# A change to a kernel

A Trainium2 kernel in raw Bass. Each change is traced through the code before it is run; then its result is given, and at the end why.

## The inputs

From the reference program:

~~~python
D_MODEL = 1024
BATCH = 1
SEQ = 512
DEPTH = 1
HEAD_DIM = 64
A_Q_HEADS = 8
A_KV_HEADS = 2
A_WINDOW = 128
B_GROUPS = ((128, 1), (512, 4), (2048, 16))
B_HEADS_PER_GROUP = 8
A_WIDTH = A_Q_HEADS * HEAD_DIM
B_WIDTH = B_HEADS_PER_GROUP * HEAD_DIM
N_BRANCHES = 2
N_BUCKETS = 32
MAX_DISTANCE = 1024
REL_HEADS = A_Q_HEADS + len(B_GROUPS) * B_HEADS_PER_GROUP
PROJ_SIZES = (A_WIDTH, A_KV_HEADS * HEAD_DIM, A_KV_HEADS * HEAD_DIM,
              len(B_GROUPS) * B_WIDTH, len(B_GROUPS) * B_WIDTH, len(B_GROUPS) * B_WIDTH,
              A_WIDTH, B_WIDTH, N_BRANCHES * D_MODEL)
IN_WIDTH = sum(PROJ_SIZES)
EPS = 1e-6
NEG_INF = -1e30
DEPTH_2 = 2
D_MIX = D_MODEL
A_HEADS = 4
A_WIDTH_2 = A_HEADS * HEAD_DIM
A_CHUNK = 128
B_HEADS = 8
B_DK = 64
B_DV = 64
B_WIDTH_2 = B_HEADS * B_DV
B_CONV = 4
B_CHUNK = 64
C_HEADS = 4
C_DK = 32
C_DV = 64
C_KEY = C_HEADS * C_DK
C_WIDTH = C_HEADS * C_DV
C_RANK = 16
C_TAU = 16.0
C_CHUNK = 64
D_FF = 2816
EPS_2 = 1e-5
def setup_inputs(seed=0):
    out = dict(first_inputs(seed))
    for name, value in second_inputs(seed + 1).items():
        if name != "x":
            out[name + "_2"] = value
    return out
def setup_inputs(seed=0):
    import zlib
    import numpy as np
    out = dict(_drawn_inputs(seed))
    spreads = {}
    factors = {'norm_gain': 8.0,
     'q_norm_a': 8.0,
     'k_norm_a': 8.0,
     'q_norm_b': 8.0,
     'k_norm_b': 8.0,
     'sink_a': 8.0,
     'b_merge': 8.0,
     'sgu_ln_g_2': 8.0,
     'sgu_ln_b_2': 58.326,
     'sgu_b_2': 3.52,
     'gdn_norm_g_2': 2.719,
     'gla_gate_up_2': 3.661,
     'gla_gate_b_2': 8.0,
     'gla_norm_g_2': 5.053}
    for name, (base, spread) in spreads.items():
        noise = np.random.default_rng([zlib.crc32(name.encode()), seed]).standard_normal(out[name].shape)
        drawn = base * np.exp(spread * noise) if base else spread * noise
        out[name] = jnp.asarray(drawn.astype(out[name].dtype))
    for name, factor in factors.items():
        out[name] = (out[name] * factor).astype(out[name].dtype)
    return out
~~~

## The kernel

This version passes the check below. Parts that the changes do not touch are left out, as marked.

~~~python
# ... lines 1 to 5 stand in the diff
F32 = mybir.dt.float32
F32R = mybir.dt.float32r
ALU = mybir.AluOpType
ACT = mybir.ActivationFunctionType
AXX = mybir.AxisListType.X
P = 128
TOK = 512
D = 1024
KT = D // P
# ... lines 15 to 20 left out
CH = 64
NCH = TOK // CH
PAIRS = 4
# ... lines 24 to 70 left out
def slots():
    steps = [(6, 7), (8, 9), (10, 11)] + [(12 + 3 * i, 13 + 3 * i, 14 + 3 * i) for i in range(13)]
    share, last = {}, {0: -5, 1: -5, 2: -4, 3: -3, 4: -2, 5: -1}
    for n, tiles in enumerate(steps):
        size = [(j, 0.53 if tile_kind(j)[0] == "v" else 1.0) for j in tiles for _ in range(48 if tile_kind(j)[0] == "v" else 24)]
        total = sum(w for _, w in size)
        at = 0.0
# ... lines 78 to 88 left out
def norm_slots():
    at = [-1, -1]
# ... lines 91 to 95 left out
def buckets(rel):
    half, exact, far = 16, 8, 1024
# ... lines 98 to 106 left out
    for g, (mid, step) in enumerate(((255, 1), (255, 1), (127, 1), (127, 4))):
# ... lines 108 to 111 left out
def const_columns():
    at, parts = {}, []
# ... lines 114 to 117 left out
        at[name] = (n, a.shape[1])
# ... lines 119 to 145 left out
CONST_AT, CONSTS = const_columns()
# ... lines 147 to 151 left out
LV_DVE = 4 * 8
PAIR_DVE = 9
SIGNALS = {
    "mean_matrix_set": "1 / D is written",
    "apart_pe": "nobody waits for these three: such an increment stands between a wait and",
    "apart_dve": "an instruction that is to carry no wait of its own",
# ... lines 158 to 216 left out
    "gate_act": "ScalarE: steps of the decay logits, sigmoid of beta",
    "gate_dve": "VectorE: steps of the decay sums",
    "spatial_pool": "GpSimd: masked w, gain, bias",
    "spatial_pe": "mixed tokens of two heads",
    "spatial_std": "root of the variance",
    "spatial_dve": "VectorE: statistics, norm, bias",
# ... lines 223 to 227 left out
    "by_token_ps": "a pair's values, then keys by token in PSUM",
    "by_token_sb": "and in SBUF",
# ... lines 230 to 250 left out
    "tile_done": "the first tile of a chunk of the first block is in PSUM",
# ... lines 252 to 258 left out
    "att_values": "times the values",
    "att_out": "a pair of heads' outputs in SBUF",
    "stat_ps": "maxima, then sums as rows in PSUM",
    "stat_pad": "columns behind the last group's maxima and sums are set",
    "stat_step": "VectorE's steps of the shared maxima, the denominators and the factors",
    "stat_exp": "exponentials of the factors, then of the sink",
    "y_factor": "a pair's factors over its features",
    "y_weighted": "outputs times factors",
    "y_sum": "sums of the dilated groups",
    "y_gated": "gated",
    "y_hi": "hi part",
    "y_lo": "lo part",
    "merge_gate": "sigmoid of a chunk's first tile",
    "merge_step": "gated branches, and their sum",
    "merge_hi": "hi part of the sum",
    "merge_lo": "lo part",
# ... lines 275 to 288 stand in the diff
    "level_t": "T, or its transpose, brought up to date",
    "level_l": "masked L",
    "level_x_less": "X - I of the last level (VectorE)",
    "level_inverse": "the last T's transpose, back in its head's half (ScalarE)",
    "wu_ps": "a pair's -(T beta k exp(gamma))^T, then T beta v in PSUM",
    "w_sb": "the former in SBUF (ScalarE)",
    "u_sb": "the latter in SBUF (VectorE)",
    "rec_state": "the state before a chunk",
# ... lines 297 to 303 left out
def program(nc, stream, pk, sg, consts, bias_consts, rel, p1, x_in, out):
    with ExitStack() as ctx:
# ... lines 306 to 331 left out
        kN = sb("kN", 120, [P, PAIRS, NCH, CH])
        vN = sb("vN", 128, [P, PAIRS, NCH, CH])
        pT = sb("pT", 136, [P, PAIRS, NCH, CH])
        LT = sb("LT", 144, [P, PAIRS, NCH, CH])
        Tm = sb("Tm", 152, [P, PAIRS, NCH, CH])
        TT = sb("TT", 160, [P, PAIRS, NCH, CH])
        tmp = sb("tmp", 168, [P, 6, TOK])
# ... lines 339 to 341 left out
        gN = sb("gN", 192, [P, NCH, PAIRS])
        bN = sb("bN", 192.125, [P, NCH, PAIRS])
        bgN = sb("bgN", 192.25, [P, NCH, PAIRS])
        kdN = sb("kdN", 192.375, [P, NCH, PAIRS])
# ... lines 346 to 370 left out
        ps = nc.alloc_psum_tensor("ps", [P, 8, TOK], F32)
        Xb = qkv[:, 8:12, :].rearrange("p a (c t) -> p a c t", t=CH)
# ... lines 373 to 422 left out
        def chunks(v):
            return v.rearrange("p (c t) -> p c t", t=CH)
# ... lines 425 to 467 left out
        def row_spread(l, pe, g, a, bank):
            nc.tensor.matmul(ps[:, bank, :], sel[32 * a:32 * a + 8, 0, :], tmp[32 * a:32 * a + 8, 0, :], start=True, stop=True).then_inc(s["head_spread"], 1)
        def row_roots(l, act, g):
            act.wait_ge(s["head_ms"], l * GROUPS + g + 1)
            nc.scalar.activation(tmp[:, 0, :], ps[:, 5, :], ACT.Sqrt, scale=64.0, bias=eps_col("eps_l2")).then_inc(s["head_std"], 1)
        def row_reciprocals(l, dve, g):
            dve.wait_ge(s["head_std"], l * GROUPS + g + 1)
            nc.vector.reciprocal(tmp[:, 0, :], tmp[:, 0, :]).then_inc(s["head_rstd"], 1)
# ... lines 476 to 496 left out
        def between(l, pe, j, q):
            te = nc.tensor
            g = j - 8
            at = (j, q)
# ... lines 501 to 506 left out
                pe.sem_inc(s["apart_pe"], 1)
# ... lines 508 to 532 left out
                pe.sem_inc(s["apart_pe"], 1)
# ... lines 534 to 538 left out
                pe.sem_inc(s["apart_pe"], 1)
# ... lines 540 to 561 left out
                pe.sem_inc(s["apart_pe"], 1)
# ... lines 563 to 568 left out
                pe.sem_inc(s["apart_pe"], 1)
# ... lines 570 to 574 left out
                pe.sem_inc(s["apart_pe"], 1)
# ... lines 576 to 596 left out
        def in_products_act(l, act, round_chunk):
            ac = nc.scalar
            into = {IN_AU: (au, ACT.Gelu_apprx_tanh), IN_AV: (av, ACT.Gelu_apprx_tanh), IN_CR: (cr, ACT.Silu)}
            for j in range(IN_Z):
# ... lines 601 to 611 left out
                if c >= 0:
                    for k in range(2):
                        t = 2 * c + k
                        ac.activation(qkv[:, t, :], ps[:, 2 * p + k, :], ACT.Copy, scale=params[:, PK_CONV + 4 * t + 3:PK_CONV + 4 * t + 4]).then_inc(s["conv_first"], 1)
# ... lines 616 to 618 left out
                if j == IN_CR:
                    act.wait_ge(s["gla_dve"], l * 16 + 3)
                    ac.activation(tmp[:, 0, :], bcum[:, :], ACT.Exp, scale=1 / 16).then_inc(s["gla_gate_act"], 1)
                    ac.activation(tmp[:, 1, :], bcum[:, :], ACT.Exp, scale=-1 / 16).then_inc(s["gla_gate_act"], 1)
                    ac.activation(gtA[:, :], chunks(bcum[:, :])[:, :, 63], ACT.Exp, scale=1 / 16).then_inc(s["gla_gate_act"], 1)
                    act.wait_ge(s["gla_dve"], l * 16 + 4)
                    ac.activation(tmp[:, 2, :], tmp[:, 2, :], ACT.Exp, scale=1 / 16).then_inc(s["gla_gate_act"], 1)
# ... lines 626 to 629 left out
                if c == 4:
                    act.wait_ge(s["gla_pe"], l * 4 + 4)
                    for a in range(2):
                        for b in range(2):
                            ac.activation(oA[:, a, :].rearrange("p (t b i) -> p b t i", b=2, i=CH)[:, b], ps[:, 6 + b, 256 * a:256 * a + 256].rearrange("p (t i) -> p t i", i=CH),
                                          ACT.Copy).then_inc(s["gla_out"], 1)
# ... lines 636 to 641 left out
                if c == 1:
                    act.wait_ge(s["gla_pe"], l * 4 + 2)
                    ac.activation(kdA[:, :, :].rearrange("p a b -> p (a b)"), ps[:, 5, :], ACT.Copy).then_inc(s["gla_keys"], 1)
# ... lines 645 to 648 left out
        def gates_act(l, act):
# ... lines 650 to 653 left out
            ac.activation(tmp[32:40, 3, :], rows[32:40, :], ACT.Abs, bias=params[32:40, PK_DT:PK_DT + 1]).then_inc(s["gate_act"], 1)
            act.wait_ge(s["gla_gate_act"], l * 7 + 1)
            ac.activation(la[:, :], la[:, :], ACT.Exp, scale=-1.0).then_inc(s["gla_gate_act"], 1)
            act.wait_ge(s["gate_act"], l * 5 + 1)
            ac.activation(tmp[32:40, 3, :], tmp[32:40, 3, :], ACT.Exp, scale=-1.0).then_inc(s["gate_act"], 1)
# ... lines 659 to 662 left out
            ac.activation(tmp[32:40, 3, :], tmp[32:40, 3, :], ACT.Ln, bias=1.0).then_inc(s["gate_act"], 1)
            ac.activation(decay_sum[0:8, :], rows[0:8, :], ACT.Sigmoid).then_inc(s["gate_act"], 1)
        def in_products_dve(l, dve, rest_chunk):
            ve = nc.vector
            a0 = l * 16
            for j in range(IN_Z):
# ... lines 669 to 689 left out
                if c == 0:
                    dve.wait_ge(s["columns_ps"], l + 1)
                    ve.tensor_copy(gN[:, :, :].rearrange("p a b -> p (a b)"), ps[:, 4, 0:32]).then_inc(s["columns_sb"], 1)
                    ve.tensor_copy(bN[:, :, :].rearrange("p a b -> p (a b)"), ps[:, 5, 0:32]).then_inc(s["columns_sb"], 1)
# ... lines 694 to 734 left out
        def gates_dve(l, dve):
# ... lines 736 to 740 left out
            ve.tensor_tensor(la[:, :], bcum[:, :], la[:, :], ALU.subtract).then_inc(s["gla_dve"], 1)
# ... lines 742 to 744 left out
            ve.tensor_tensor(chunks(tmp[:, 2, :]), chunks(bcum[:, :])[:, :, 63].unsqueeze(2).to_broadcast([P, NCH, CH]), chunks(bcum[:, :]),
                             ALU.subtract).then_inc(s["gla_dve"], 1)
# ... lines 747 to 749 left out
            ve.tensor_tensor(rows[32:40, :], rows[32:40, :], tmp[32:40, 3, :], ALU.add).then_inc(s["gate_dve"], 1)
# ... lines 751 to 754 left out
        def decayed_qk(l, dve):
# ... lines 756 to 758 left out
            ve.scalar_tensor_tensor(out=cqk[:, 0, :], in0=cqk[:, 0, :], scalar=32.0 ** -0.5, in1=tmp[:, 0, :], op0=ALU.mult, op1=ALU.mult).then_inc(s["gla_dve"], 1)
            ve.tensor_tensor(tmp[:, 1, :], tmp[:, 1, :], cqk[:, 1, :], ALU.mult).then_inc(s["gla_dve"], 1)
            dve.wait_ge(s["gla_gate_act"], l * 7 + 7)
            dve.wait_ge(s["gla_dve"], a0 + 6)
            ve.tensor_tensor(cqk[:, 1, :], cqk[:, 1, :], tmp[:, 2, :], ALU.mult).then_inc(s["gla_dve"], 1)
        def spatial_sums(l, dve):
# ... lines 765 to 769 left out
            for t in range(4):
                dve.wait_ge(s["spatial_dve"], g0 + t + 1)
                dve.sem_inc(s["apart_dve"], 1)
                ve.bn_aggr(mv[:, t, :], stat[:, t, :]).then_inc(s["spatial_dve"], 1)
        def spatial_norm(l, dve):
# ... lines 775 to 779 left out
            for t in range(4):
                ve.tensor_scalar(av[:, t, :], av[:, t, :], mv[:, t, 0:1], sgt[:, t:t + 1], ALU.subtract, ALU.mult).then_inc(s["spatial_dve"], 1)
        def spatial_mixed(l, dve):
            ve = nc.vector
            a0 = l * 16
            for a in range(2):
                dve.wait_ge(s["spatial_pe"], l * 2 + a + 1)
                z4 = ps[:, 6 + a, :].rearrange("p (t i) -> p t i", i=P)
                bs = sgp[:, SG_BS + a * P:SG_BS + (a + 1) * P].unsqueeze(1).to_broadcast([P, 4, P])
# ... lines 789 to 791 left out
            dve.wait_ge(s["spatial_done"], l * 2 + 2)
            ve.memset(stA[:, 0, :], 0.0).then_inc(s["spatial_dve"], 1)
        def gla_states(l, dve):
            ve = nc.vector
            a0 = l * 16
            dve.wait_ge(s["gla_pe"], l * 4 + 3)
            for c in range(NCH - 1):
                ve.scalar_tensor_tensor(out=stA[:, c + 1, :], in0=stA[:, c, :], scalar=gtA[:, c:c + 1], in1=ps[:, 6 + c % 2, (c // 2) * CH:(c // 2 + 1) * CH],
# ... lines 800 to 806 stand in the diff
            te = nc.tensor
            d0 = l * PAIR_DVE * PAIRS
            def pair(pr):
                if pr:
                    pe.wait_ge(s["pair_dve"], d0 + (pr - 1) * PAIR_DVE + 5)
                else:
                    pe.wait_ge(s["head_normed"], l * NORMED + 8)
                pe.sem_inc(s["apart_pe"], 1)
                for c in range(NCH):
# ... lines 816 to 818 left out
                if pr:
                    pe.wait_ge(s["pair_act"], l * 8 + pr * 2 - 1)
                    pe.wait_ge(s["pair_dve"], d0 + (pr - 1) * PAIR_DVE + 7)
                else:
                    pe.wait_ge(s["head_normed"], l * NORMED + 10)
                    pe.wait_ge(s["head_std"], l * GROUPS + 3)
                    pe.sem_inc(s["apart_pe"], 1)
                te.matmul(ps[:, 5, :], sel[32:40, pr, :], decay_sum[32:40, :], start=True, stop=True)
                te.matmul(ps[:, 6, :], sel[0:8, pr, :], decay_sum[0:8, :], start=True, stop=True)
                for c in range(NCH):
# ... lines 829 to 832 left out
            def turned(pr):
                pe.wait_ge(s["pair_dve"], d0 + pr * PAIR_DVE + 8)
                pe.sem_inc(s["apart_pe"], 1)
                for c in range(NCH):
                    for b in (0, 64):
                        mm = te.matmul(ps[b:b + 64, TURNED[pr], c * CH:(c + 1) * CH], tmp[b:b + 64, 4 + pr % 2, c * CH:(c + 1) * CH],
                                       C("eye64")[b:b + 64, :], start=True, stop=True)
                mm.then_inc(s["pair_turned"], 1)
            def by_token(src, pr, bank):
                for c in range(NCH):
                    for b in (0, 64):
                        mm = te.matmul(ps[b:b + 64, bank, c * CH:(c + 1) * CH], src[b:b + 64, pr, c * CH:(c + 1) * CH],
                                       C("eye64")[b:b + 64, :], start=True, stop=True)
                mm.then_inc(s["by_token_ps"], 1)
            def first_t_done(pr):
                pe.wait_ge(s["pair_dve"], d0 + (pr + 1) * PAIR_DVE + 3)
# ... lines 849 to 853 left out
            pair(0)
            z_tile(IN_Z, 1)
            pair(1)
# ... lines 857 to 859 left out
            pair(2)
# ... lines 861 to 863 left out
            pe.sem_inc(s["apart_pe"], 1)
# ... lines 865 to 867 left out
            pair(3)
            first_t_done(1)
            turned(2)
            pe.wait_ge(s["by_token_sb"], l * 8 + 1)
            pe.sem_inc(s["apart_pe"], 1)
            by_token(vT, 1, V_BANK[1])
            pe.wait_ge(evac[1], n_evac(l, 1, OFF_IN) + IN_Z // 2 + 1)
            pe.sem_inc(s["apart_pe"], 1)
            for pr in (2, 3):
                by_token(vT, pr, V_BANK[pr])
            for pr, ready in ((0, (s["pair_act"], l * 8 + 7)), (1, (s["pair_dve"], d0 + 3 * PAIR_DVE + 5)), (2, (s["pair_dve"], d0 + 3 * PAIR_DVE + 6)), (3, (s["pair_dve"], d0 + 3 * PAIR_DVE + 7))):
# ... lines 879 to 936 stand in the diff
            pe.sem_inc(s["apart_pe"], 1)
            for pr in range(PAIRS):
                for c in range(NCH):
                    for b in (0, 64):
                        mm = te.matmul(ps[b:b + 64, pr, c * CH:(c + 1) * CH], bk[b:b + 64, pr, c, :], TT[b:b + 64, pr, c, :], start=True, stop=True)
                mm.then_inc(s["wu_ps"], 1)
            for pr in range(PAIRS):
                for c in range(NCH):
                    for b in (0, 64):
                        mm = te.matmul(ps[b:b + 64, 4 + pr, c * CH:(c + 1) * CH], TT[b:b + 64, pr, c, :], vN[b:b + 64, pr, c, :], start=True, stop=True)
# ... lines 947 to 949 left out
            for c in range(NCH):
                st = state[:, c % 2]
                pe.wait_ge(s["rec_state"], l * 9 + c + 1)
                pe.sem_inc(s["apart_pe"], 1)
# ... lines 954 to 956 left out
                if c >= 2:
                    pe.wait_ge(s["rec_out_sb"], l * 8 + c - 1)
                    pe.sem_inc(s["apart_pe"], 1)
# ... lines 960 to 964 left out
                pe.sem_inc(s["apart_pe"], 1)
# ... lines 966 to 972 left out
        def mixer_act(l, act, round_chunk):
            ac = nc.scalar
            d0 = l * PAIR_DVE * PAIRS
            n = c_no(l, OFF_IN)
            def pair(pr):
                late = pr > 0
                act.wait_ge(s["pair_dve"], d0 + pr * PAIR_DVE - late + 2)
                ac.activation(tmp[:, 1, :], ps[:, 5, :], ACT.Exp).then_inc(s["pair_act"], 1)
                act.wait_ge(s["pair_dve"], d0 + pr * PAIR_DVE - late + 3)
                ac.activation(tmp[:, 2, :], tmp[:, 2, :], ACT.Exp).then_inc(s["pair_act"], 1)
            def gate(j):
                p = j % 2
                act.wait_ge(s["chunk_used"], n + j + 1)
                ac.activation(zs[:, 2 * p:2 * p + 2, :], ps[:, 2 * p:2 * p + 2, :], ACT.Silu).then_inc(evac[p], 1)
            def by_token(dst, pr, m, bank):
                act.wait_ge(s["by_token_ps"], l * 8 + m + 1)
# ... lines 989 to 998 stand in the diff
            moved(0)
            pair(1)
            moved(1)
            pair(2)
            by_token(vN, 0, 0, V_BANK[0])
            gate(IN_Z + 1)
            moved(2)
            pair(3)
            mix_hi(l, act, ((0, au[:, 0, :], "spatial_done", 1), (1, au[:, 1, :], "spatial_done", 2), (6, cr[:, 0, :], "gla_done", 1), (7, cr[:, 1, :], "gla_done", 2)))
            for pr in range(1, PAIRS):
                by_token(vN, pr, pr, V_BANK[pr])
            moved(3)
            for pr in range(PAIRS):
                act.wait_ge(s["mixed_lo"], l * 8 + pr + 1)
                by_token(kN, pr, 4 + pr, K_BANK[pr])
            act.wait_ge(s["pair_dve"], d0 + PAIR_DVE * PAIRS)
            ac.activation(gtot[:, :, :], glast[:, :, :], ACT.Exp).then_inc(s["factor_act"], 1)
            ac.activation(egN[:, :, :], gN[:, :, :], ACT.Exp).then_inc(s["factor_act"], 1)
            act.wait_ge(s["factor_dve"], l * 2 + 1)
            ac.activation(kdN[:, :, :], kdN[:, :, :], ACT.Exp).then_inc(s["factor_act"], 1)
# ... lines 1019 to 1032 stand in the diff
                ac.activation(nwT[:, pr, :, :], chunks(ps[:, pr, :]), ACT.Copy, scale=-1.0).then_inc(s["w_sb"], 1)
            for c in range(NCH):
                act.wait_ge(s["rec_out"], l * 8 + c + 1)
                ac.activation(oT[:, :, c * CH:(c + 1) * CH], ps[:, 1 + c % 2, 0:256].rearrange("p (a t) -> p a t", t=CH), ACT.Copy).then_inc(s["rec_out_sb"], 1)
            act.wait_ge(s["rec_out_sb"], l * 8 + 8)
            act.wait_ge(s["rec_state"], l * 9 + 9)
            norm_squares(l, act, 3, [oT[:, pr, :] for pr in range(PAIRS)], 1)
            norm_roots(l, act, 3, 4, 2, 1.0, eps_col("eps2"))
            mix_hi(l, act, [(2 + pr, oT[:, pr, :], "delta_done", pr + 1) for pr in range(PAIRS)])
        def mix_hi(l, act, tiles):
            act.wait_ge(s["chunk_used"], c_no(l, OFF_OUT))
            for k, src, name, n in tiles:
                act.wait_ge(s[name], l * {"spatial_done": 2, "delta_done": 4, "gla_done": 2}[name] + n)
                nc.scalar.activation(xh[:, k, :], src, ACT.Copy).then_inc(s["mixed_hi"], 1)
        def mix_rest(l, pool, tiles, n0):
            for m, (k, src) in enumerate(tiles):
                pool.wait_ge(s["mixed_hi"], l * 8 + n0 + m + 1)
                nc.gpsimd.tensor_tensor(xl[:, k, :], src, xh[:, k, :].bitcast(F32), ALU.subtract).then_inc(s["mixed_lo"], 1)
        def mixer_pool(l, pool):
            gp = nc.gpsimd
            for j in range(IN_Z):
                if j >= 2:
                    rest(pool, c_no(l, OFF_IN) + j + 2, j % 2)
                if j == 2:
                    pool.wait_ge(s["spatial_params_in"], l * 16 + 16)
                    gp.tensor_tensor(sgw, sgw, C("upper128").unsqueeze(1).to_broadcast([P, 4, P]), ALU.mult).then_inc(s["spatial_pool"], 1)
                if j == 6:
                    pool.wait_ge(s["spatial_dve"], l * 16 + 13)
                    gp.tensor_tensor(av[:, :, :], av[:, :, :], sgp[:, SG_G:SG_G + 256].unsqueeze(1).to_broadcast([P, 4, 256]), ALU.mult).then_inc(s["spatial_pool"], 1)
                    pool.wait_ge(s["spatial_pool"], l * 3 + 2)
                    gp.tensor_tensor(av[:, :, :], av[:, :, :], sgp[:, SG_B:SG_B + 256].unsqueeze(1).to_broadcast([P, 4, 256]), ALU.add).then_inc(s["spatial_pool"], 1)
            for pr in range(PAIRS):
                d0 = l * PAIR_DVE * PAIRS + pr * PAIR_DVE
                if pr == 3:
                    mix_rest(l, pool, ((0, au[:, 0, :]), (1, au[:, 1, :]), (6, cr[:, 0, :]), (7, cr[:, 1, :])), 0)
                if pr < 3:
                    pool.wait_ge(s["pair_dve"], d0 + 5)
                    gp.tensor_tensor(pT[:, pr], pT[:, pr], bc(C("upper64")), ALU.mult).then_inc(s["pair_pool"], 1)
                pool.wait_ge(s["pair_moved"], l * PAIRS + pr + 1)
                gp.tensor_tensor(TT[:, pr], bc(C("eye64")), TT[:, pr], ALU.subtract).then_inc(s["pair_pool"], 1)
                if pr == 3:
                    gp.tensor_tensor(pT[:, pr], pT[:, pr], bc(C("upper64")), ALU.mult).then_inc(s["pair_pool"], 1)
            a0 = CONST_AT["upT2"][0]
            def masks(lev):
                for pr in range(PAIRS):
                    pool.wait_ge(s["level_x"], l * 20 + lev * 4 + pr + 1)
                    pool.sem_inc(s["apart_pool"], 1)
                    gp.tensor_tensor(chunks(tmp[:, pr, :]), LT[:, pr], bc(const[:, lev * 64 + a0:lev * 64 + a0 + 64]), ALU.mult).then_inc(s["level_l"], 1)
            def by_token(v, pr):
                return v[:, :, pr].unsqueeze(2).to_broadcast([P, NCH, CH])
            for lev in range(PAIRS):
                if lev:
                    masks(lev)
                else:
                    pool.wait_ge(s["by_token_sb"], l * 8 + 8)
                    pool.wait_ge(s["factor_dve"], l * 2 + 2)
                    pool.wait_ge(s["factor_act"], l * 3 + 3)
                gp.tensor_tensor(bk[:, lev], kN[:, lev], by_token(bgN, lev), ALU.mult).then_inc(s["factored"], 1)
                pool.wait_ge(s["factored"], l * 2 * PAIRS + 2 * lev + 1)
                gp.tensor_tensor(kN[:, lev], kN[:, lev], by_token(kdN, lev), ALU.mult).then_inc(s["factored"], 1)
            masks(PAIRS)
            for j in (IN_Z, IN_Z + 1):
                rest(pool, c_no(l, OFF_IN) + j + 2, j % 2)
            mix_rest(l, pool, [(2 + pr, oT[:, pr, :]) for pr in range(PAIRS)], 4)
        def mixer_dve(l, dve):
            ve = nc.vector
            d0 = l * PAIR_DVE * PAIRS
            def first_t(pr):
                dve.wait_ge(s["pair_turned"], l * 4 + pr + 1)
                ve.tensor_tensor(Tm[:, pr], bc(C("eye64")), chunks(ps[:, TURNED[pr], :]), ALU.subtract).then_inc(s["pair_dve"], 1)
            for pr in range(PAIRS):
                late = pr > 0
                e0 = d0 + pr * PAIR_DVE - late
                a1 = l * 8 + pr * 2
                R, bR, kk, qk = (chunks(ps[:, m, :]) for m in (5, 6, 7, 4))
                def done(n):
                    dve.wait_ge(s["pair_dve"], e0 + n)
                dve.wait_ge(s["pair_ps"], l * 4 + pr + 1)
                ve.tensor_tensor(chunks(tmp[:, 0, :]), R, col(gN[:, :, pr]), ALU.subtract).then_inc(s["pair_dve"], 1)
                ve.tensor_copy(glast[:, :, pr], R[:, :, 63]).then_inc(s["pair_dve"], 1)
# ... lines 1113 to 1115 left out
                ve.tensor_scalar(tmp[:, 2, :], tmp[:, 0, :], 0.0, None, ALU.min).then_inc(s["pair_dve"], 1)
# ... lines 1117 to 1119 left out
                ve.tensor_tensor(qT[:, pr, :], qT[:, pr, :], tmp[:, 1, :], ALU.mult).then_inc(s["pair_dve"], 1)
                dve.wait_ge(s["pair_act"], a1 + 2)
                ve.tensor_tensor(pT[:, pr], qk, chunks(tmp[:, 2, :]), ALU.mult).then_inc(s["pair_dve"], 1)
                ve.tensor_tensor(chunks(tmp[:, 3, :]), chunks(tmp[:, 2, :]), bR, ALU.mult).then_inc(s["pair_dve"], 1)
                done(6 + late)
                ve.tensor_tensor(LT[:, pr], chunks(tmp[:, 3, :]), kk, ALU.mult).then_inc(s["pair_dve"], 1)
                done(7 + late)
                if pr >= 2:
                    dve.wait_ge(s["pair_moved"], l * PAIRS + pr - 1)
                ve.tensor_tensor(chunks(tmp[:, 4 + pr % 2, :]), LT[:, pr], bc(C("upT1")), ALU.mult).then_inc(s["pair_dve"], 1)
# ... lines 1130 to 1133 left out
            first = CONST_AT["upT2"][0]
            def mask(pr):
                dve.wait_ge(s["level_x"], l * 20 + pr + 1)
                ve.tensor_tensor(chunks(tmp[:, pr, :]), LT[:, pr], bc(const[:, first:first + 64]), ALU.mult).then_inc(s["level_l"], 1)
            mask(0)
            mask(1)
            first_t(PAIRS - 1)
            ve.memset(state[:, 0], 0.0).then_inc(s["rec_state"], 1)
            k0 = l * 2
            ve.tensor_tensor(kdN[:, :, :], glast[:, :, :], gN[:, :, :], ALU.subtract).then_inc(s["factor_dve"], 1)
            mask(2)
# ... lines 1145 to 1158 stand in the diff
                dve.wait_ge(s["level_x"], l * 20 + 16 + pr + 5)
                ve.tensor_tensor(Xb[:, pr], chunks(ps[:, pr, :]), bc(C("eye64")), ALU.subtract).then_inc(s["level_x_less"], 1)
            for pr in range(PAIRS):
                dve.wait_ge(s["wu_ps"], l * 8 + 4 + pr + 1)
                ve.tensor_copy(u_own[:, pr, :, :], chunks(ps[:, 4 + pr, :])).then_inc(s["u_sb"], 1)
            dve.wait_ge(s["u_sb"], l * 4 + 4)
            for c in range(NCH):
                dve.wait_ge(s["rec_u"], l * 8 + c + 1)
# ... lines 1167 to 1172 left out
                ve.tensor_tensor(tmp[:, 0, 0:256].rearrange("p (a t) -> p a t", t=CH), state[:, c % 2], gtot[:, c, :].unsqueeze(2).to_broadcast([P, PAIRS, CH]),
# ... lines 1174 to 1176 left out
                ve.tensor_tensor(state[:, (c + 1) % 2], tmp[:, 0, 0:256].rearrange("p (a t) -> p a t", t=CH), ps[:, 3, 0:256].rearrange("p (a t) -> p a t", t=CH),
# ... lines 1178 to 1185 left out
        def own(v, r):
# ... lines 1187 to 1207 left out
        def rest(pool, n, p):
            pool.wait_ge(s["chunk_hi"], n + 1)
            pool.wait_ge(s["chunk_lo"], n)
            nc.gpsimd.tensor_tensor(wl[:, p, :], raw[:, p, :], wh[:, p, :].bitcast(F32), ALU.subtract).then_inc(s["chunk_lo"], 1)
        def block1_pool(pool):
# ... lines 1213 to 1215 left out
            for k in H_POOL:
                pool.wait_ge(s["h_tile_hi"], k + 1)
                gp.tensor_tensor(xl[:, k, :], h_new[:, k % 4, :], xh[:, k, :].bitcast(F32), ALU.subtract).then_inc(s["h_tile_lo"], 1)
# ... lines 1219 to 1243 left out
            for pr in range(PAIRS):
# ... lines 1245 to 1248 left out
                for b in range(2):
                    k = 2 * pr + b
                    pool.wait_ge(s["y_hi"], k + 1)
                    gp.tensor_tensor(yl[:, 4 * b + pr, :], group_out[:, b, pr, :], yh[:, 4 * b + pr, :].bitcast(F32), ALU.subtract).then_inc(s["y_lo"], 1)
            for f in range(4):
                pool.wait_ge(s["merge_hi"], f + 1)
                gp.tensor_tensor(merge_l[:, 2 * f:2 * f + 2, :], merge[:, 4, :, :], merge_h[:, 2 * f:2 * f + 2, :].bitcast(F32), ALU.subtract).then_inc(s["merge_lo"], 1)
            for k in range(KT):
                pool.wait_ge(s["x1_hi"], k + 1)
                gp.tensor_tensor(xl[:, k, :], x[:, k, :], xh[:, k, :].bitcast(F32), ALU.subtract).then_inc(s["x_parts"], 1)
# ... lines 1259 to 1262 left out
        def block1_act(act, round_chunk):
            ac = nc.scalar
            def first_chunk(p):
                act.wait_ge(landed[p], 16)
                ac.activation(wh[:, p, :], raw[:, p, :], ACT.Copy).then_inc(s["chunk_hi"], 1)
# ... lines 1268 to 1277 left out
            for k in range(KT):
                act.wait_ge(s["h_tile"], k + 1)
                ac.activation(xh[:, k, :], h_new[:, k % 4, :], ACT.Copy).then_inc(s["h_tile_hi"], 1)
            first_chunk(1)
            act.wait_ge(s["h_tile_hi"], KT)
            def side(k):
                ac.activation(own(side_h[:, k, :], 4), view(xh[:, k, :].bitcast(F32), 4), ACT.Copy).then_inc(s["side_hi"], 1)
            for k in range(4):
                side(k)
            def copy_out(j):
# ... lines 1288 to 1291 left out
                if kind == "v":
                    w, col = VW[ORDER[a // 4]], v_col(a)
                    ac.activation(vg[:, 2 * t:2 * t + 2, col:col + w], src[:, 0:2 * w].rearrange("p (a b) -> p a b", a=2), ACT.Copy).then_inc(s["tile_copied"], 1)
                elif kind == "z":
                    if a == 6:
                        act.wait_ge(s["qk_normed"], len(QK))
                    ac.activation(gate_tile(a), src, ACT.Copy).then_inc(s["tile_copied"], 1)
                else:
# ... lines 1300 to 1302 left out
                    if kind == "q":
                        ac.activation(back(bsq[:, m % 2, :]), tiled(src, r), ACT.Square).then_inc(s["qk_square"], 1)
                        ac.activation(back(qg[:, q_slot(a), :]), tiled(src, r), ACT.Copy).then_inc(s["tile_copied"], 1)
                    else:
                        ac.activation(own(bsq[:, m % 2, :], r), view(src, r), ACT.Square).then_inc(s["qk_square"], 1)
                        ac.activation(own(kg[:, k_slot(a), :], r), view(src, r), ACT.Copy).then_inc(s["tile_copied"], 1)
# ... lines 1309 to 1313 left out
            for q in range(-2, SLOTS + 3):
# ... lines 1315 to 1328 left out
                if 0 <= q < SLOTS:
                    for u in (2 * q, 2 * q + 1):
                        _, g, h, i = unit(u)
# ... lines 1332 to 1384 left out
        def block1_dve(dve, rest_chunk):
# ... lines 1386 to 1415 left out
            def normed(m):
                kind, a = tile_kind(QK[m])
                first = a < 4
# ... lines 1419 to 1432 left out
            for q in range(SLOTS + 1):
                if q >= 1:
                    for v in (2 * q - 2, 2 * q - 1):
                        _, g, _, i = unit(v)
# ... lines 1437 to 1441 left out
                if q < SLOTS:
# ... lines 1443 to 1450 left out
                    for u in (2 * q, 2 * q + 1):
                        _, g, h, i = unit(u)
# ... lines 1453 to 1465 left out
            def step(n):
# ... lines 1467 to 1533 left out
        def block1_pe(pe):
# ... lines 1535 to 1537 left out
            pe.sem_inc(s["apart_pe"], 1)
# ... lines 1539 to 1624 left out
                pe.sem_inc(s["apart_pe"], 1)
# ... lines 1626 to 1647 left out
            for q in range(SLOTS + 2):
                if q >= 2:
                    two = (2 * q - 4, 2 * q - 3)
                    n, g, _, i = unit(two[0])
# ... lines 1652 to 1666 left out
                if 1 <= q < SLOTS + 1:
# ... lines 1668 to 1670 left out
                    for v in two:
                        _, g, _, i = unit(v)
# ... lines 1673 to 1680 left out
                if q < SLOTS:
                    two = (2 * q, 2 * q + 1)
                    n, g, _, i = unit(two[0])
# ... lines 1684 to 1750 left out
        def _(sp):
# ... lines 1752 to 1767 left out
        def _(pool):
# ... lines 1769 to 1798 left out
        def _(act):
# ... lines 1800 to 1829 left out
            def half(n, h):
                act.wait_ge(landed[1], (n - 1) * 8 + 16)
                act.wait_ge(s["chunk_used"], n - 1)
                c = slice(1024 * h, 1024 * h + 1024)
                op = ac.activation(wh[:, 1, c], raw[:, 1, c], ACT.Copy)
                if h:
                    op.then_inc(s["chunk_hi"], 1)
# ... lines 1837 to 1901 left out
        def _(dve):
# ... lines 1903 to 1993 left out
            dve.sem_inc(s["level_t"], 8)
# ... lines 1995 to 2047 left out
        def _(pe):
# ... lines 2049 to 2056 left out
            def chunk_t(l, off, i, p, cols=256, order=range(KT), ready=None):
                n = c_no(l, off) + i
                pe.wait_ge(s["chunk_lo"], n + 1)
                if ready:
                    for m, k in enumerate(order):
                        ready(k)
                        for j in range(cols // P):
                            cs = slice(k * cols + j * P, k * cols + (j + 1) * P)
# ... lines 2065 to 2179 left out
            def first_two(l, off, ready):
# ... lines 2181 to 2184 left out
                def products(p, k):
                    for j in range(2):
                        c = 256 * k + P * j
                        for a, (w, r) in enumerate(((wh, xh), (wh, xl), (wl, xh))):
                            mm = te.matmul(ps[:, 2 * p + j, :], w[:, p, c:c + P], r[:, k, :], start=(k == 0 and a == 0), stop=(k == KT - 1 and a == 2))
                    if k == KT - 1:
                        mm.then_inc(s["chunk_used"], 1)
# ... lines 2192 to 2200 left out
            pe.sem_inc(s["level_x"], 4)
            pe.sem_inc(s["level_tx"], 4)
# ... lines 2203 to 2212 left out
                pe.sem_inc(s["apart_pe"], 1)
# ... lines 2214 to 2228 left out
                        pe.sem_inc(s["apart_pe"], 1)
# ... lines 2230 to 2274 left out
                pe.sem_inc(s["apart_pe"], 1)
# ... lines 2276 to 2376 left out
~~~

## The check

Each version is built for the chip and then run in the instruction-level simulator with its race detector on. The run must end, and the outputs must be finite and agree with the reference within bounds. A version can fail by a data race, a semaphore race, a deadlock, NaN or inf, wrong values, a read of memory that it has not written, or a refusal by the build. The simulator fills memory that was never written with NaN and refuses most reads of bytes that still belong to an earlier tile.

## Change 1, to the kernel above

~~~diff
--- before.py
+++ after.py
@@ -1,5 +1,5 @@
 from contextlib import ExitStack
-from itertools import chain
+from itertools import chain, zip_longest
 import numpy as np
 import concourse.bass as bass
 from concourse import mybir
@@ -275,14 +275,14 @@
     "x1_hi": "hi part of the block's outcome",
     "pair_ps": "products of a pair",
     "pair_turned": "the first step's entries transposed in PSUM",
-    "pair_moved": "the first step's entries in the other half of the partitions (ScalarE)",
+    "pair_moved": "the first step's entries in the half of T's transpose: own for pair 0, the other for the rest (ScalarE)",
     "pair_dve": "VectorE's steps",
     "pair_act": "ScalarE's",
     "pair_pool": "GpSimd's",
     "factor_act": "exponentials of the factors by token",
     "factor_dve": "factors ahead of their exponentials, beta exp(gamma)",
     "factored": "keys of a pair times factors (GpSimd)",
-    "values_factored": "values of a pair times beta (VectorE)",
+    "values_factored": "values of a pair times beta (ScalarE)",
     "level_x": "X = (L masked) T in PSUM",
     "level_tx": "T X and its transpose in PSUM",
     "level_x_sb": "X in SBUF",
@@ -800,7 +800,7 @@
                                         op0=ALU.mult, op1=ALU.add).then_inc(s["gla_dve"], 1)
                 dve.wait_ge(s["gla_dve"], a0 + 9 + c)
             ve.memset(exp_a[0:1, 1:2], 0.0).then_inc(s["gla_dve"], 1)
-        TURNED = (3, 0, 0, 1)
+        TURNED = (3, 0, 0, 3)
         V_BANK = (1, 1, 2, 3)
         K_BANK = (5, 4, 6, 7)
         def mixer_pe(l, pe, chunk_q, out_early):
@@ -879,58 +879,102 @@
                 pe.wait_ge(*ready)
                 pe.sem_inc(s["apart_pe"], 1)
                 by_token(kT, pr, K_BANK[pr])
-            pe.wait_ge(s["by_token_sb"], l * 8 + 2)
+            pe.wait_ge(s["by_token_sb"], l * 8 + 4)
             turned(3)
+            def half(pr, b):
+                return b if pr == 0 else 64 - b
+            def first(pr):
+                for c in range(NCH):
+                    for b in (0, 64):
+                        o = half(pr, b)
+                        mm = te.matmul(ps[o:o + 64, pr, c * CH:(c + 1) * CH], tmp[b:b + 64, pr, c * CH:(c + 1) * CH],
+                                       Tm[b:b + 64, pr, c, :], start=True, stop=True)
+                    yield
+                mm.then_inc(s["level_x"], 1)
+            def second(pr, a, bank):
+                for c in range(NCH):
+                    for b in (0, 64):
+                        o = half(pr, b)
+                        lt, rt, at = ((TT, Xb, b), (Xb, TT, o))[a]
+                        mm = te.matmul(ps[at:at + 64, bank, c * CH:(c + 1) * CH], lt[o:o + 64, pr, c, :], rt[o:o + 64, pr, c, :], start=True, stop=True)
+                    yield
+                if a or pr == 0:
+                    mm.then_inc(s["level_tx"], 1)
+            def last_product(pr):
+                for c in range(NCH):
+                    for b in (0, 64):
+                        o = half(pr, b)
+                        mm = te.matmul(ps[b:b + 64, 4 + pr, c * CH:(c + 1) * CH], Xb[o:o + 64, pr, c, :], TT[o:o + 64, pr, c, :], start=True, stop=True)
+                    yield
+                mm.then_inc(s["level_tx"], 1)
+            def together(*products):
+                pe.sem_inc(s["apart_pe"], 1)
+                for _ in zip_longest(*products):
+                    pass
+            def masked(lev, pr):
+                pe.wait_ge(s["level_l"], l * 20 + lev * 4 + pr + 1)
+            def up_to_date(lev, n):
+                pe.wait_ge(s["level_t"], l * LV_DVE + lev * 8 + n)
+            def x_copied(lev, pr):
+                pe.wait_ge(s["level_x_sb"], l * 16 + lev * 4 + pr + 1)
+            def factor_ready(pr):
+                pe.wait_ge(s["pair_pool"], l * 2 * PAIRS + (7 if pr == 3 else 2 * pr + 2))
+            def firsts_0_1(lev):
+                masked(lev, 0)
+                masked(lev, 1)
+                up_to_date(lev, 4)
+                together(first(0), first(1))
+            def seconds_3(lev):
+                x_copied(lev, 3)
+                together(second(3, 0, 4), second(3, 1, 3))
+            def rest_of_level(lev, opening):
+                masked(lev, 2)
+                up_to_date(lev, 5)
+                if opening:
+                    factor_ready(0)
+                x_copied(lev, 0)
+                together(second(0, 0, 0), first(2))
+                if opening:
+                    pe.wait_ge(s["by_token_sb"], l * 8 + 6)
+                    factor_ready(1)
+                x_copied(lev, 1)
+                up_to_date(lev, 7)
+                together(second(1, 0, 4), second(1, 1, 5))
+                if opening:
+                    pe.wait_ge(s["pair_dve"], d0 + PAIR_DVE * PAIRS)
+                masked(lev, 3)
+                up_to_date(lev, 8)
+                together(second(0, 1, 1), first(3))
+                if opening:
+                    pe.wait_ge(s["by_token_sb"], l * 8 + 8)
+                    factor_ready(2)
+                x_copied(lev, 2)
+                together(second(2, 0, 6), second(2, 1, 7))
             pe.wait_ge(s["pair_dve"], d0 + PAIR_DVE * PAIRS - 1)
             pe.wait_ge(s["by_token_sb"], l * 8 + 4)
-            pe.sem_inc(s["apart_pe"], 1)
-            def level(lev, last, first=False):
-                for pr in range(PAIRS):
-                    if first and pr == 1:
-                        pe.wait_ge(s["pair_dve"], d0 + PAIR_DVE * PAIRS)
-                    pe.wait_ge(s["level_l"], l * 20 + lev * 4 + pr + 1)
-                    pe.wait_ge(s["level_t"], l * LV_DVE + lev * 8 + 2 * pr + 1)
-                    pe.sem_inc(s["apart_pe"], 1)
-                    for c in range(NCH):
-                        for b in (0, 64):
-                            o = 64 - b
-                            mm = te.matmul(ps[o:o + 64, pr, c * CH:(c + 1) * CH], tmp[b:b + 64, pr, c * CH:(c + 1) * CH],
-                                           Tm[b:b + 64, pr, c, :], start=True, stop=True)
-                    mm.then_inc(s["level_x"], 1)
-                if last:
-                    inverse()
-                    return
-                for pr in range(PAIRS):
-                    if first and pr == 3:
-                        pe.wait_ge(s["pair_pool"], l * 2 * PAIRS + 7)
-                    if pr < 2:
-                        pe.wait_ge(s["by_token_sb"], l * 8 + 6 + 2 * pr)
-                    pe.wait_ge(s["level_x_sb"], l * 16 + lev * 4 + pr + 1)
-                    pe.wait_ge(s["level_t"], l * LV_DVE + lev * 8 + 2 * pr + 6)
-                    pe.sem_inc(s["apart_pe"], 1)
-                    t = 4 + 2 * (pr % 2)
-                    for c in range(NCH):
-                        cs = slice(c * CH, (c + 1) * CH)
-                        for b in (0, 64):
-                            o = 64 - b
-                            te.matmul(ps[b:b + 64, t, cs], TT[o:o + 64, pr, c, :], Xb[o:o + 64, pr, c, :], start=True, stop=True)
-                        for o in (64, 0):
-                            mm = te.matmul(ps[o:o + 64, t + 1, cs], Xb[o:o + 64, pr, c, :], TT[o:o + 64, pr, c, :], start=True, stop=True)
-                    mm.then_inc(s["level_tx"], 1)
-            def inverse():
-                for pr in range(PAIRS):
-                    pe.wait_ge(s["level_x_less"], l * 4 + pr + 1)
-                    pe.wait_ge(s["level_t"], l * LV_DVE + LV_DVE + 5 + pr)
-                    pe.sem_inc(s["apart_pe"], 1)
-                    for c in range(NCH):
-                        for b in (0, 64):
-                            o = 64 - b
-                            mm = te.matmul(ps[b:b + 64, 4 + pr, c * CH:(c + 1) * CH], Xb[o:o + 64, pr, c, :], TT[o:o + 64, pr, c, :], start=True, stop=True)
-                    mm.then_inc(s["level_tx"], 1)
-            level(0, False, True)
+            up_to_date(0, 4)
+            masked(0, 0)
+            together(first(0))
+            masked(0, 1)
+            together(first(1))
+            rest_of_level(0, True)
+            factor_ready(3)
             with pe.Fori(1, 4) as lev:
-                level(lev, False)
-            level(4, True)
+                firsts_0_1(lev)
+                seconds_3(lev - 1)
+                rest_of_level(lev, False)
+            firsts_0_1(4)
+            seconds_3(3)
+            masked(4, 2)
+            up_to_date(4, 5)
+            together(first(2))
+            masked(4, 3)
+            up_to_date(4, 8)
+            pe.wait_ge(s["level_x_less"], l * 4 + 1)
+            together(last_product(0), first(3))
+            for pr in range(1, PAIRS):
+                pe.wait_ge(s["level_x_less"], l * 4 + pr + 1)
+                together(last_product(pr))
             pe.wait_ge(s["level_inverse"], l * 4 + 4)
             pe.wait_ge(s["values_factored"], l * 4 + 4)
             pe.wait_ge(s["factored"], (l + 1) * 2 * PAIRS)
@@ -989,10 +1033,13 @@
                 ac.activation(dst[:, pr], chunks(ps[:, bank, :]), ACT.Copy).then_inc(s["by_token_sb"], 1)
             def moved(pr):
                 act.wait_ge(s["pair_dve"], d0 + (pr + 1) * PAIR_DVE - 1)
-                for b in (0, 64):
-                    o = 64 - b
-                    op = ac.activation(TT[o:o + 64, pr], chunks(tmp[b:b + 64, 4 + pr % 2, :]), ACT.Copy)
-                op.then_inc(s["pair_moved"], 1)
+                if pr == 0:
+                    ac.activation(TT[:, pr], chunks(tmp[:, 4, :]), ACT.Copy).then_inc(s["pair_moved"], 1)
+                else:
+                    for b in (0, 64):
+                        o = 64 - b
+                        op = ac.activation(TT[o:o + 64, pr], chunks(tmp[b:b + 64, 4 + pr % 2, :]), ACT.Copy)
+                    op.then_inc(s["pair_moved"], 1)
             pair(0)
             gate(IN_Z)
             round_chunk(n + IN_Z + 2, 0)
@@ -1019,14 +1066,24 @@
             def level(lev):
                 for pr in range(PAIRS):
                     act.wait_ge(s["level_x"], l * 20 + lev * 4 + pr + 5)
-                    act.wait_ge(s["level_tx"], l * 20 + lev * 4 + pr + 1)
+                    if lev:
+                        act.wait_ge(s["level_tx"], l * 24 + (lev - 1) * 5 + (3, 2, 4, 5)[pr] + 4)
+                    else:
+                        act.wait_ge(s["level_tx"], l * 24 + 4)
                     ac.activation(Xb[:, pr, :, :], chunks(ps[:, pr, :]), ACT.Copy).then_inc(s["level_x_sb"], 1)
+            def values_factored(pr):
+                for c in range(NCH):
+                    op = ac.activation(vN[:, pr, c], vN[:, pr, c], ACT.Copy, scale=bN[:, c, pr:pr + 1])
+                op.then_inc(s["values_factored"], 1)
             level(0)
             round_chunk(n + IN_Z + 3, 1)
-            with act.Fori(1, 4) as lev:
+            act.wait_ge(s["by_token_sb"], l * 8 + 4)
+            for lev in range(1, 4):
                 level(lev)
+                values_factored(lev - 1)
+            values_factored(3)
             for pr in range(PAIRS):
-                act.wait_ge(s["level_tx"], l * 20 + 16 + pr + 5)
+                act.wait_ge(s["level_tx"], l * 24 + 20 + pr + 5)
                 ac.activation(TT[:, pr, :, :], chunks(ps[:, 4 + pr, :]), ACT.Copy, scale=-1.0).then_inc(s["level_inverse"], 1)
             for pr in range(PAIRS):
                 act.wait_ge(s["wu_ps"], l * 8 + pr + 1)
@@ -1145,14 +1202,24 @@
             mask(3)
             dve.wait_ge(s["factor_act"], l * 3 + 2)
             ve.tensor_tensor(bgN[:, :, :], bN[:, :, :], egN[:, :, :], ALU.mult).then_inc(s["factor_dve"], 1)
-            dve.wait_ge(s["by_token_sb"], l * 8 + 4)
-            for pr in range(PAIRS):
-                ve.tensor_tensor(vN[:, pr], vN[:, pr], bN[:, :, pr].unsqueeze(2).to_broadcast([P, NCH, CH]), ALU.mult).then_inc(s["values_factored"], 1)
+            def less(M, pr, bank):
+                ve.tensor_tensor(M[:, pr], M[:, pr], chunks(ps[:, bank, :]), ALU.subtract).then_inc(s["level_t"], 1)
             def level(lev):
-                for pr in range(PAIRS):
-                    dve.wait_ge(s["level_tx"], l * 20 + lev * 4 + pr + 5)
-                    for a, M in enumerate((Tm, TT)):
-                        ve.tensor_tensor(M[:, pr], M[:, pr], chunks(ps[:, 4 + 2 * (pr % 2) + a, :]), ALU.subtract).then_inc(s["level_t"], 1)
+                def products(n):
+                    dve.wait_ge(s["level_tx"], l * 24 + lev * 5 + n + 4)
+                products(1)
+                less(Tm, 0, 0)
+                products(2)
+                less(Tm, 1, 4)
+                less(TT, 1, 5)
+                products(3)
+                less(TT, 0, 1)
+                products(4)
+                less(Tm, 2, 6)
+                less(TT, 2, 7)
+                products(5)
+                less(Tm, 3, 4)
+                less(TT, 3, 3)
             with dve.Fori(0, 4) as lev:
                 level(lev)
             for pr in range(PAIRS):
~~~

### Trace

1. The hunks in order.
 - Import: `zip_longest` is added.
 - Comments: `pair_moved` and `values_factored` are reworded.
 - `TURNED`: pair 3's transpose moves from PSUM bank 1 to bank 3.
 - PE: `turned(3)` waits for `by_token_sb` 4. The level code is rewritten: pair 0 works in its own half, some products are interleaved, banks are 0/1 (pair 0), 4/5 (1), 6/7 (2), 4/3 (3), with five `level_tx` increments per level.
 - ACT `moved`: pair 0 is one full-width copy. `level`: new `level_tx` thresholds; values times beta on ACT; the Fori is unrolled.
 - DVE: the value products and one wait leave; the subtractions are reordered to match the PE.

2. Do the `level_tx` counts agree? The PE starts it with `pe.sem_inc(s["level_tx"], 4)`. `if a or pr == 0` gives, in issue order: `second(0,0,0)` 1, `second(1,1,5)` 2, `second(0,1,1)` 3, `second(2,1,7)` 4, `second(3,1,3)` 5. Four levels give 20 and `last_product` gives 4, so 24 per layer. DVE waits `l * 24 + lev * 5 + n + 4`: level 0 asks 5 to 9, level 3 asks 20 to 24. ACT's final wait, `l * 24 + 20 + pr + 5`, asks 25 to 28, exactly the last products. `second(1,0,4)` carries no increment, but the matmul that does is later, and the Trainium skill's TensorE page states that matmuls complete in program order.

3. Does a generator attach its increment to the right matmul? The ninth `next` of each runs the code after its loop, and each has its own `mm`. `together(second(0,0,0), first(2))` thus puts `level_tx` on bank 0's last matmul and `level_x` on bank 2's. `zip_longest` finishes both. The `level_x` order remains pairs 0, 1, 2, 3, so 20 per layer, as `masks` and ACT count.

4. Do the `level_t` thresholds fit? DVE starts it at 8. Its order per level is Tm0, Tm1, TT1, TT0, Tm2, TT2, Tm3, TT3. `up_to_date(lev, n)` asks `lev * 8 + n`, the nth subtraction of level lev-1. At level 1, n=4 (value 12) covers Tm0, Tm1, TT1 and TT0; 5 covers Tm2; 7 covers Tm3; 8 covers TT3. Level 0 asks at most 8, already there. Level 4 asks 36 and 40; the fourth level ends at 40. Each `first` or `second` reads T matrices at or below its wait.

5. PSUM banks in a middle level, lev=2.
 - `first(0)`, `first(1)` write banks 0 and 1. Their last readers are `less(Tm, 0, 0)` and `less(TT, 0, 1)`, numbers 1 and 4: `up_to_date(lev, 4)` covers both.
 - `seconds_3(1)` writes 4 and 3. Bank 4's reader `less(Tm, 1, 4)` is number 2, covered; bank 3's X is covered by `x_copied(lev, 3)`.
 - `second(0,0,0)` follows `x_copied(lev, 0)`. `first(2)` into bank 2 follows the preceding level's `x_copied(lev, 2)`.
 - `second(1, ...)` uses 4/5: `less(Tm, 3, 4)` is number 7, awaited; bank 5's was number 3.
 - `second(0,1,1)` follows X1's copy. `first(3)` uses bank 3: `less(TT, 3, 3)` is number 8, awaited.
 - `second(2, ...)` uses 6/7, numbers 5 and 6, below 8.
 No bank has a PE write beside another engine's read.

6. The opening level and bank 3. `turned(3)` overwrites V_BANK[3]; ACT's fourth `by_token_sb` is vN of pair 3, so 4 is the right value. DVE reads bank 3 in `first_t(3)`, the 36th `pair_dve`; `first(3)` follows the wait for `d0 + PAIR_DVE * PAIRS`. Tm0 to Tm2 are needed first: e0 for pair 3 is d0+26 and its nine steps end at 35, which is awaited; the placement of `first_t(2)` among them is in left-out lines but is consistent with `late`. Bank 1 had vN0 and vN1, bank 2 vN2: both below 4. Bank 0's pair-2 transpose ends with `first_t(2)`. Keys: banks 5 and 4 need `by_token_sb` 6, banks 6 and 7 need 8; both are awaited.

7. Is TT ready in level 0? Pool's `pair_pool` sequence puts TT0 to TT3 at 2, 4, 6, 7. `factor_ready` asks `2 * pr + 2`, or 7 for pair 3, and each precedes that pair's first `second`. `factor_ready(3)` stands before the loop that opens `seconds_3(0)`.

8. Does pair 0's own half stay consistent? `moved(0)` copies `tmp[:, 4, :]` straight into TT; it waits for step 8, the write of that slot. `half(0, b)` is b, so `first(0)` puts X in half b, ACT copies it across equal partitions, `second` reads TT and Xb there, and both results land at b, beside Tm0 and TT0. For pair 1, a=0 lands at b and a=1 at o, as Tm and TT need. `last_product` lands at b in every pair. In each matmul both operands start at the same partition. Could different row tiles collide in a bank and quadrant, which the PSUM page warns of? Each product sends its two row tiles to different halves, partners use different banks, and successive uses with different mappings are separated by waits (bank 3: `first(3)` then `second(3,1,3)` by `x_copied`, and `second(3,1,3)` then the next level's `first(3)` by `up_to_date(lev, 8)`).

9. Xb reuse. ACT overwrites Xb[pr] after `(lev - 1) * 5 + (3, 2, 4, 5)[pr] + 4`: exactly the last `second` of pairs 0, 1, 2, 3. Level 0 asks `l * 24 + 4`, the total of the preceding layers. DVE's `level_x_less` writes Xb only after `products(5)` of level 3, so all readers have finished.

10. The values on ACT. vN's copies are waited for by `by_token_sb` at `l * 8 + 4`. The new operand `bN[:, c, pr:pr+1]` is a [P,1] scale, the form used by `params[:, ...]` in the convolution. bN was written by DVE in `in_products_dve`, long before the `pair_dve` values ACT has awaited. One increment per pair sits on the eighth op; ScalarE is strict FIFO. PE waits for `values_factored` 4 before reading vN, which also orders next layer's writes to bN through `wu_ps`. The products are the same as before. The removed DVE wait guarded only the removed products; DVE's later PSUM reads follow `level_tx`.

11. Can the delayed `seconds_3` form a cycle? `firsts_0_1(1)` needs DVE number 4, which needs `level_tx` 3 of level 0, issued earlier, and pool masks needing level 0's `first`, also issued. `seconds_3(0)` needs ACT's last copy of level 0. `rest_of_level(1)` then needs numbers 5, 7 and 8, all from products already issued. ACT level 1, pair 3 needs increment 5, issued before `first(3)`. At the end `last_product(0)` needs `level_x_less` 1, which needs level 4's `first(0)` and DVE's `products(5)`: both precede it. DVE's fourth `level_x_less` needs `first(3)`, issued beside `last_product(0)` with no wait on it. No cycle.

12. Last banks: `last_product` writes 4 to 7 after `up_to_date(4, 8)`, which frees all four. `first(3)` and DVE's reads of banks 0 to 2 are in different banks. The `wu_ps` matmuls follow four `level_inverse` and, through `last_product(3)`, four `level_x_less`.

13. Nothing found stands. The riskiest new access is pair 3's product in banks 4 and 3, delayed across the level boundary; `up_to_date(lev, 4)`, `x_copied(lev, 3)` and the later waits for 7 and 8 close it. The residual risk lies in left-out lines, such as the register form of `lev - 1` or other users of these banks. The forecast is a pass.

Verdict before the run: it passes the check (chance of passing: 88 in 100).

### Result

The version passed the check. It also gave the right result on a Trainium2 chip.

## Why change 1 passed

A near version failed with a data race:

~~~text
RaceCondition: Single-core race (core 0)
READ(Tm_71) without proper synchronization with prior op WRITE(Tm_71) which is DVE instruction #841, but this READ is only synchronized with DVE instructions through #840.
Prior Instruction I-4882 : DVE TensorTensor wait:S[level_tx]>=R[DVE_tmp_4879] out=[dt.float32@Tm_71_set+1024:[[2048, 128], [1, 512]]] in=[dt.float32@Tm_71_set+1024:[[2048, 128], [1, 512]], dt.float32@ps_set+3072:[[4096, 128], [1, 512]]] op=AluOpType.subtract  update:S[level_t]++1
[cut]
~~~

From that version to this one:

~~~diff
--- before.py
+++ after.py
@@ -967,4 +967,5 @@
             seconds_3(3)
             masked(4, 2)
+            up_to_date(4, 5)
             together(first(2))
             masked(4, 3)
~~~

The easiest place to break was the peeled last level, where `first(2)` has `Tm` of pair 2 as its moving operand. `less(Tm, 2, 6)` is the fifth `level_t` increment of a level. With the start value 8, the fourth level's is 8 + 24 + 5 = 37, and `up_to_date(4, 5)` asks exactly `4 * 8 + 5` = 37.

The near version lacked only that line. Its strongest earlier wait was `up_to_date(4, 4)`, value 36, reached by `less(TT, 0, 1)`. The message fits: the write is a subtract at `Tm_71_set+1024`, which is pair 2 at 512 elements per pair, from `ps_set+3072`, which is bank 6. It is DVE #841, and the read is synchronized only through #840. The message names no reader; it is likely `together(first(2))` after `masked(4, 2)`. `masked` waits for `level_l`, whose increments for level 4 are GpSimd's and order nothing against this VectorE write. `up_to_date(4, 8)` comes only afterwards.

The old kernel had `lev * 8 + 2 * pr + 1`, which is 37 for pair 2 of level 4. The looped levels have `up_to_date(lev, 5)` in `rest_of_level`. The rule, from the message, is that a cross-engine read must be synchronized with the last prior write. The counts come from the code.

The trace in hindsight. The forecast was right. Step 4 decided it by counting the subtractions and noting that "5 covers Tm2", the fact whose wait the near version lacked. One phrase there is false: "Level 4 asks 36 and 40" leaves out 37, from `up_to_date(4, 5)`; the asks are 36, 37 and 40. The trace never named that line for the peeled level. The other counts recompute.

Step 6 rested on left-out lines for `first_t(2)`. Step 10 used strict FIFO for an increment on the eighth operation; the ScalarE pages do not say that this orders completion. The pass settles these two in the simulator, and the register form of `lev - 1` left open in step 13; on the chip only the right result is shown.

To carry over. When one level of a loop is written out separately and its products are regrouped, recount, for each operand of each product there, the wait that covers its last writer on the other engine. A wait on another engine's mask does not replace it, unless that engine had waited for that writer, directly or through other engines' waits, before the mask.
